# A change to a kernel

A Trainium2 kernel in Tile. Each change is traced through the code before it is run; then its result is given, and at the end why.

## The inputs

From the reference program:

~~~python
D_MODEL = 2048
BATCH = 1
SEQ = 512
DEPTH = 1
PLE_DIM = 256
RMS_EPS = 1e-6
N_HEADS = 16
QK_NOPE_DIM = 128
QK_ROPE_DIM = 64
V_HEAD_DIM = 128
QK_HEAD_DIM = QK_NOPE_DIM + QK_ROPE_DIM
Q_LORA_RANK = 768
KV_LORA_RANK = 512
ROPE_THETA = 10000.0
Q_BLOCK = 128
D_RNN = D_MODEL
RNN_BLOCKS = 16
RNN_BLOCK_DIM = D_RNN // RNN_BLOCKS
CONV_WIDTH = 4
LRU_C = 8.0
PEER_HEADS = 8
N_KEYS = 128
N_EXPERTS = N_KEYS * N_KEYS
PEER_QUERY_DIM = 256
PEER_HALF = PEER_QUERY_DIM // 2
PEER_TOPK = 16
PEER_CHUNK = 128
IN_SPLITS = (Q_LORA_RANK, KV_LORA_RANK, QK_ROPE_DIM, D_RNN, D_RNN, D_MODEL, D_MODEL)
IN_WIDTH = Q_LORA_RANK + KV_LORA_RANK + QK_ROPE_DIM + 2 * D_RNN + 2 * D_MODEL
kernel_name = 'hybrid_mla_rglru_peer_block'
~~~

The reference program's inputs, by name, type and shape:

~~~text
x: float32 [1, 512, 2048]
p: float32 [1, 1, 512, 256]
attn_norm: float32 [1, 2048]
w_in: float32 [1, 2048, 9536]
b_gate: float32 [1, 4096]
q_norm: float32 [1, 768]
w_uq: float32 [1, 768, 3072]
kv_norm: float32 [1, 512]
w_ukv: float32 [1, 512, 4096]
w_attn_o: float32 [1, 2048, 2048]
conv_w: float32 [1, 4, 2048]
conv_b: float32 [1, 2048]
w_rg_a: float32 [1, 16, 128, 128]
b_rg_a: float32 [1, 16, 128]
w_rg_x: float32 [1, 16, 128, 128]
b_rg_x: float32 [1, 16, 128]
lru_lambda: float32 [1, 2048]
w_rnn_o: float32 [1, 2048, 2048]
w_out: float32 [1, 2048, 2048]
ffn_norm: float32 [1, 2048]
w_peer_q: float32 [1, 2048, 2048]
peer_subkeys: float32 [1, 8, 2, 128, 128]
peer_u: float32 [1, 16384, 2048]
peer_v: float32 [1, 16384, 2048]
ple_norm: float32 [1, 2048]
w_ple_gate: float32 [1, 2048, 2048]
w_ple_proj: float32 [1, 256, 2048]
final_norm: float32 [2048]
~~~

## The kernel

This version passes the check below. Parts that the changes do not touch are left out, as marked.

~~~python
from collections import deque
import numpy as np
import concourse.bass as bass
from concourse import mybir
F32 = mybir.dt.float32
F32R = mybir.dt.float32r
I32 = mybir.dt.int32
U32 = mybir.dt.uint32
BF16 = mybir.dt.bfloat16
AF = mybir.ActivationFunctionType
OP = mybir.AluOpType
AX = mybir.AxisListType
PSUM = bass.MemoryType.PSUM
DRAM = bass.MemoryType.DRAM
T = 512
D = 2048
NB = 4
KD = D // 128
H = 16
EPS = 1e-6
NEG = -1.0e30
TD = 384
EG = 4
E0 = 48
TG = 128
# ... lines 26 to 31 stand in the diff
BG_U = 3.2
BG_V = 3.0
BG_V0 = (2.0, 3.4, 3.4, 0.0)
_COLS = {}
_off = 0
for _n, _k in (("attn_norm", 16), ("b_gate", 32), ("q_norm", 6), ("kv_norm", 4), ("conv_w", 64), ("conv_b", 16),
               ("b_rg_a", 16), ("b_rg_x", 16), ("lru_lambda", 16), ("ffn_norm", 16), ("ple_norm", 16),
               ("final_norm", 16)):
    _COLS[_n] = (_off, _k)
    _off += _k
NVEC = _off
def body(tc, A, dbg=None):
    nc = tc.nc
    with (
        tc.tile_pool(name="const", bufs=1) as cp,
        tc.tile_pool(name="gran", bufs=16) as gp,
        tc.tile_pool(name="wts", bufs=2) as wp,
        tc.tile_pool(name="work", bufs=2) as kp,
        tc.tile_pool(name="psum", bufs=2, space=PSUM) as pp,
        tc.tile_pool(name="scratch", bufs=1, space=DRAM) as dp,
        tc.manual_schedule(),
    ):
        Block(tc, A, dbg, cp, gp, wp, kp, pp, dp).run()
class Block:
    def __init__(self, tc, A, dbg, cp, gp, wp, kp, pp, dp):
        self.tc, self.nc, self.A, self.dbg = tc, tc.nc, A, dbg
        self.cp, self.gp, self.wp, self.kp, self.pp, self.dp = cp, gp, wp, kp, pp, dp
        self.bg = deque()
# ... lines 60 to 63 left out
    def gran(self, name, shape=(128, 4, T), dt=F32):
        return self.gp.tile(list(shape), dt, name=name, tag="g8")
    def work(self, name, shape=(128, T), dt=F32):
        return self.kp.tile(list(shape), dt, name=name, tag="w2", bufs=13)
# ... lines 68 to 71 left out
    def bank(self, name):
        return self.pp.tile([128, T], F32, name=name, tag=name, bufs={"acc": 3, "sc": 2, "tr": 2, "sm": 1}[name])
# ... lines 74 to 76 left out
        if self.dbg is not None and name in self.dbg:
            self.nc.sync.dma_start(self.dbg[name], ap)
    def col(self, name, k):
        return self.vec[:, _COLS[name][0] + k:_COLS[name][0] + k + 1]
    def split(self, hi, lo, src):
        self.nc.scalar.activation(hi, src, AF.Copy)
        self.nc.vector.tensor_tensor(lo, src, hi.bitcast(F32), OP.subtract)
    def split_gain(self, hi, lo, src, g):
        self.nc.scalar.activation(hi, src, AF.Copy, scale=g)
        self.nc.vector.scalar_tensor_tensor(lo, src, g, hi.bitcast(F32), op0=OP.mult, op1=OP.subtract)
# ... lines 87 to 89 left out
    def square_sum(self, acc, src, first, eng=None):
        nc = self.nc
        if first:
            nc.scalar.activation(acc, src, AF.Square)
        else:
            sq = self.work("sq")
            nc.scalar.activation(sq, src, AF.Square)
            (eng or nc.vector).tensor_tensor(acc, acc, sq, OP.add)
    def rstd(self, out, acc, dim):
        nc = self.nc
        ps = self.bank("sm")
        accs = acc if isinstance(acc, list) else [acc]
        for tb in range(NB):
            for i, a in enumerate(accs):
                nc.tensor.matmul(ps[:, tb:tb + 1], a[:, tb * 128:(tb + 1) * 128], self.ones[:, 0:1], start=i == 0,
                                 stop=i == len(accs) - 1)
        v = self.small("rv", (128, NB))
        nc.vector.tensor_scalar(v, ps[:, 0:NB], 1.0 / dim, EPS, OP.mult, OP.add)
        r = self.small("rr", (128, NB))
        nc.gpsimd.tensor_tensor(r, v, self.mhalf, OP.pow)
        yield 1.0
        dg = self.work("diag", (128, NB, 128))
        for tb in range(NB):
            nc.vector.tensor_scalar(dg[:, tb], self.ident, r[:, tb:tb + 1], None, op0=OP.mult)
        yield 1.0
        ps = self.bank("sm")
        for tb in range(NB):
            nc.tensor.matmul(ps[:, tb * 128:(tb + 1) * 128], self.ones, dg[:, tb], start=True, stop=True)
        R = self.work("R")
        nc.scalar.activation(R, ps, AF.Copy)
        out.append(R)
        yield 1.0
    def background(self, us):
        self.credit = min(self.credit + us, 4.0) if self.bg else 0.0
        while self.bg and self.credit > 0.0:
            try:
                self.credit -= next(self.bg[0])
            except StopIteration:
                self.bg.popleft()
    def drain(self, flush=True):
        if self.dbg is not None:
            print("drain", [getattr(b, "__name__", b) for b in self.bg], len(self.later))
        while self.bg or (flush and self.later):
            if flush:
                due, self.later = self.later, []
                for x in due:
                    x[1]()
            self.credit = 0.0
            self.background(4.0)
    def defer(self, quarters, fn):
        self.later.append([quarters, fn])
# ... lines 141 to 161 left out
    def split_hi(self, un):
# ... lines 163 to 165 left out
        self.nc.scalar.activation(un["hi"], un["raw"], AF.Copy)
    def split_lo(self, un):
        n = un.get("n", 2048)
        c = int(n * un.get("pool", 0.3))
        for eng, x in ((self.nc.gpsimd, slice(0, c)), (self.nc.vector, slice(c, n))):
            if x.stop > x.start:
                eng.tensor_tensor(un["lo"][:, x], un["raw"][:, x], un["hi"][:, x].bitcast(F32), OP.subtract)
    def run_units(self, units):
        nc = self.nc
        n = len(units)
        for u, un in enumerate(units):
            if u > 0 and "post" in units[u - 1]:
                units[u - 1]["post"]()
# ... lines 179 to 183 left out
            for s in range(4):
# ... lines 185 to 193 left out
                if "step" in un:
                    un["step"](s)
                self.quarter(un.get("bg", 6.0) / 4.0, un.get("rate", 1.0))
        if "post" in units[-1]:
            units[-1]["post"]()
    def proj_unit(self, w, src, post, K=KD, n=T, bank="acc", **kw):
        hold = {}
        def mms(hi, lo):
            ps = hold["ps"] = self.bank(bank)
            wk = kcols(hi, lo, K)
            return chunks(mm_list(ps[:, :n], [(wk[k], src(k)) for k in range(K)]))
        return dict(w=w, mms=mms, post=lambda: post(hold["ps"]), **kw)
    def run(self):
        nc, A = self.nc, self.A
# ... lines 208 to 214 left out
        self.iota = self.const("iota", (128, 128))
        xg = [self.gran("xg") for _ in range(4)]
        nc.sync.dma_start(self.vec, A["vecs"])
        self.load(units[0])
        for g in range(4):
            nc.sync.dma_start(xg[g], A["xT"][:, 4 * g:4 * g + 4])
        self.load(units[1])
        nc.sync.dma_start(self.ident, A["ident"])
        mtmp = self.work("mtmp", (128, 128))
        nc.sync.dma_start(mtmp, A["mask"])
        nc.sync.dma_start(self.iota, A["iota"])
# ... lines 226 to 233 left out
        for g in range(4):
            self.zh.append(self.gran("zh", dt=F32R))
            self.zl.append(self.gran("zl", dt=F32R))
            for j in range(4):
                self.split_gain(self.zh[g][:, j], self.zl[g][:, j], xg[g][:, j], self.col("attn_norm", 4 * g + j))
# ... lines 239 to 241 left out
            for x in {0: (0,), 1: (), 2: (1,), 3: (2, 3)}[g]:
                for j in range(4):
                    eng, acc = (nc.gpsimd, accs[0]) if j < 2 else (nc.vector, accs[1])
                    new = x == 0 and j % 2 == 0
                    sq = acc if new else self.work("sq")
                    if j == 0:
                        eng.tensor_tensor(sq, xg[x][:, j], xg[x][:, j], OP.mult)
                    else:
                        nc.scalar.activation(sq, xg[x][:, j], AF.Square)
                    if not new:
                        eng.tensor_tensor(acc, acc, sq, OP.add)
        nc.vector.tensor_copy(self.ident_r, self.ident)
        nc.vector.tensor_copy(self.mask_r, mtmp)
        self.R = []
        first = units[0].pop("post")
        stats = self.rstd(self.R, accs, D)
        for q in (5, 6, 7):
            self.defer(q, lambda: next(stats))
        self.defer(7, first)
        self.defer(14, lambda: self.bg.append(self.softplus()))
        self.run_units(units)
        nc = self.nc
        R = []
        for _ in self.rstd(R, self.fsum[0], D):
            pass
        for g in range(4):
            for j in range(4):
                d = self.h2[g][:, j]
                gcol = self.col("final_norm", 4 * g + j)
                if j == 3:
                    nc.scalar.activation(d, d, AF.Copy, scale=gcol)
                    nc.gpsimd.tensor_tensor(d, d, R[0], OP.mult)
                else:
                    nc.vector.scalar_tensor_tensor(d, d, gcol, R[0], op0=OP.mult, op1=OP.mult)
            nc.sync.dma_start(A["out"][:, 4 * g:4 * g + 4], self.h2[g])
    def zsrc(self, k):
        return self.zh[k // 4][:, k % 4], self.zl[k // 4][:, k % 4]
    def softplus(self):
        nc = self.nc
        lam = self.vec[:, _COLS["lru_lambda"][0]:_COLS["lru_lambda"][0] + 16]
        self.sp8, self.nsp8 = self.const("sp8", (128, 16)), self.const("nsp8", (128, 16))
        e, y, y2, s = (self.small(n, (128, 16)) for n in ("spe", "spy", "spy2", "sps"))
        nc.scalar.activation(e, lam, AF.Abs)
        nc.scalar.activation(e, e, AF.Exp, scale=-1.0)
        nc.vector.tensor_scalar(y, e, 2.0, None, op0=OP.add)
        nc.vector.reciprocal(y, y)
        nc.vector.tensor_tensor(y, e, y, OP.mult)
# ... lines 289 to 301 left out
    def mixer_units(self):
        nc, A = self.nc, self.A
# ... lines 304 to 312 left out
        lat_units.append(self.proj_unit(A["w_in"][42], self.zsrc, self.kr_post))
        lat_units += [self.lat_unit(0, m, 6, 32, "q_norm", 768) for m in range(6)]
        first = lat_units[0]
        def tables():
            self.rope_g = self.gran("rope_g", (128, 2, T))
            nc.sync.dma_start(self.rope_g[:, 0], A["rope_c"])
            nc.sync.dma_start(self.rope_g[:, 1], A["rope_s"])
            self.lat = [self.gran("lat", dt=F32R) for _ in range(5)]
        first["start"] = tables
        units += lat_units
        units += [self.proj_unit(A["w_in"][43 + m], self.zsrc, self.gate_post(m)) for m in range(32)]
        return units
    def xr_unit(self, grp, g, j):
        nc, A = self.nc, self.A
        m = 4 * g + j
        def post(ps):
# ... lines 329 to 331 left out
            nc.vector.tensor_tensor(xr, ps, self.R[0], OP.mult)
            x_ = grp["xc"][:, j]
            nc.vector.tensor_scalar(x_, xr, self.col("conv_w", 48 + m), self.col("conv_b", m), OP.mult, OP.add)
            for w in (2, 1, 0):
                nc.vector.scalar_tensor_tensor(x_[:, 3 - w:], xr[:, :T - 3 + w], self.col("conv_w", 16 * w + m),
# ... lines 337 to 339 left out
            nc.sync.dma_start(graw, A["w_rg"][m])
            self.defer(0, lambda: self.split(xh, xl, x_))
            def gates():
                gl = self.work("ghl", (128, 2, 256), F32R)
                self.split(gl[:, 0], gl[:, 1], graw)
                self.defer(0, lambda: products(gl))
            def products(gl):
                for q, (dst, b) in enumerate((("rg", "b_rg_a"), ("ig", "b_rg_x"))):
                    pg = self.bank("tr")
                    qs = slice(q * 128, (q + 1) * 128)
                    self.mm3(pg, [((gl[:, 0, qs], gl[:, 1, qs]), (xh, xl))])
                    nc.scalar.activation(grp[dst][:, j], pg, AF.Sigmoid, bias=self.col(b, m))
                if j == 3:
                    self.defer(0, lambda: self.bg.append(self.recurrence(grp, g)))
            self.defer(1, gates)
        return self.proj_unit(A["w_in"][m], self.zsrc, post)
    def yr_unit(self, grp, g, j):
        nc, A = self.nc, self.A
        def post(ps):
            if j == 0:
                grp["yr"] = self.gran("yr")
            nc.vector.tensor_tensor(grp["yr"][:, j], ps, self.R[0], OP.mult)
            if j == 3:
                self.bg.append(self.branch(grp, g))
        return self.proj_unit(A["w_in"][16 + 4 * g + j], self.zsrc, post)
# ... lines 365 to 386 left out
    def branch(self, grp, g):
# ... lines 388 to 394 left out
        self.defer(2, lambda: nc.sync.dma_start(self.y_d[g], yr))
# ... lines 396 to 398 left out
    def lat_unit(self, off, m, K, base, gname, dim):
        nc, A = self.nc, self.A
        def post(ps):
            if m == 0:
                self.lraw = [self.gran("lraw") for _ in range((K + 3) // 4)]
# ... lines 404 to 406 left out
            nc.vector.tensor_tensor(d, ps, self.R[0], OP.mult)
            self.square_sum(self.lsum, d, m == 0)
            if m == K - 1:
                Rl = []
                self.bg.append(self.rstd(Rl, self.lsum, dim))
                self.bg.append(norm(raw, Rl))
        def norm(raw, Rl):
            for k in range(K):
                d = raw[k // 4][:, k % 4]
                nc.vector.tensor_tensor(d, d, Rl[0], OP.mult)
                self.split_gain(self.lat_at(off + k), self.lat_at(10 + off + k), d, self.col(gname, k))
                yield 1.3
        return self.proj_unit(A["w_in"][base + m], self.zsrc, post)
    def rope(self, dst_h, dst_l, src):
# ... lines 421 to 424 left out
        def rest():
            nc.gpsimd.tensor_tensor(sw, sw, self.rope_g[:, 1], OP.mult)
            nc.vector.tensor_tensor(src, src, self.rope_g[:, 0], OP.mult)
            self.defer(0, lambda: rest2())
        def rest2():
            nc.vector.tensor_tensor(src, src, sw, OP.add)
            self.split(dst_h, dst_l, src)
        self.defer(1, rest)
    def kr_post(self, ps):
        self.kpe_h, self.kpe_l = self.work("kpe_h", dt=F32R), self.work("kpe_l", dt=F32R)
        t = self.work("t1")
        self.nc.vector.tensor_tensor(t, ps, self.R[0], OP.mult)
        self.defer(0, lambda: self.rope(self.kpe_h, self.kpe_l, t))
    def gate_post(self, m):
        nc = self.nc
        def post(ps):
            t = self.work("t1")
            nc.vector.tensor_tensor(t, ps, self.R[0], OP.mult)
            nc.scalar.activation(t, t, AF.Sigmoid, bias=self.col("b_gate", m))
            nc.scalar.dma_start(self.gates_d[m], t)
        return post
# ... lines 446 to 456 left out
    def unit_a(self, pair, hp):
        nc = self.nc
        hold = {}
        def mms(hi, lo):
            hold["r"], hold["q"] = self.bank("acc"), self.bank("acc")
# ... lines 462 to 464 left out
        def step(s):
            if s == 2:
                t = self.work("t1")
                nc.scalar.activation(t, hold["r"], AF.Copy)
                qr = pair["qr"] = self.gran("qr", (128, 2, T), F32R)
                self.rope(qr[:, 0], qr[:, 1], t)
        def post():
            qk = pair["qk0"] = self.gran("qk", (128, 4, T), F32R)
            self.split(qk[:, 0], qk[:, 1], hold["q"])
        return dict(w=self.A["w_uq"][hp][:, :1536], n=1536, mms=mms, post=post, step=step, rate=1.0)
    def unit_b(self, pair, hp):
        hold = {}
        def mms(hi, lo):
# ... lines 478 to 480 left out
            hold["k"] = [self.bank("acc"), self.bank("acc")]
# ... lines 482 to 484 left out
            for th in range(2):
                ps = hold["v"][th] = self.bank("acc" if th == 0 else "tr")
                for tb in (2 * th, 2 * th + 1):
                    pairs = []
                    for k in range(4):
                        ch, cl = self.ckv(k)
                        ts = slice(tb * 128, (tb + 1) * 128)
                        vs = slice(1024 + k * 256, 1280 + k * 256)
                        pairs.append(((ch[:, ts], cl[:, ts]), (hi[:, vs], lo[:, vs])))
                    lst = mm_list(ps[:, (tb % 2) * 256:(tb % 2 + 1) * 256], pairs)
                    if tb % 2 == 0:
# ... lines 496 to 499 left out
        def v_split(th):
            vv = pair["vv"]
            ps = hold["v"][th].rearrange("p (b n) -> p b n", b=2)
            self.split(vv[:, 0, 2 * th:2 * th + 2], vv[:, 1, 2 * th:2 * th + 2], ps)
        def step(s):
            if s == 1:
                self.split(pair["qk0"][:, 2], pair["qk0"][:, 3], hold["k"][0])
            if s == 2:
                qk = pair["qk1"] = self.gran("qk", (128, 4, T), F32R)
                self.split(qk[:, 2], qk[:, 3], hold["k"][1])
            if s == 3:
                v_split(0)
        def post():
            v_split(1)
            self.attn.append([0, self.attend(pair, hp, 0)])
        return dict(w=self.A["w_ukv"][hp], mms=mms, post=post, step=step, rate=1.5)
    def unit_c(self, pair, hp):
        def post(ps):
            self.split(pair["qk1"][:, 0], pair["qk1"][:, 1], ps)
            self.attn.append([0, self.attend(pair, hp, 1)])
        return self.proj_unit(self.A["w_uq"][hp][:, 1536:], self.cq, post, K=6, n=T, rate=0.5) | {"n": 768}
    def attend(self, pair, hp, j):
# ... lines 522 to 524 left out
        hb = slice(64 * j, 64 * j + 64)
        P = []
        pg = self.gran("pg", (128, 2048))
        def scores(i):
            n = (i + 1) * 128
            qs = slice(i * 128, n)
            ps = self.bank("sc")
# ... lines 532 to 537 left out
            for z, (o, a, b) in enumerate(mms):
# ... lines 539 to 550 left out
        def transposed(kb):
            ps = self.bank("tr")
# ... lines 553 to 557 left out
            self.split(ph[:, :n], pl[:, :n], ps[:, :n])
            return ph[:, :n], pl[:, :n]
        def values(kb, pt):
            vh, vl = (vv[:, x, kb, j * 128:(j + 1) * 128] for x in range(2))
            for z, (a, b) in enumerate(((vh, pt[0]), (vh, pt[1]), (vl, pt[0]))):
# ... lines 563 to 578 left out
        po = self.bank("sm")
# ... lines 580 to 594 left out
        nc.scalar.activation(t, po, AF.Copy)
        nc.scalar.dma_start(self.o_d[2 * hp + j], t)
    def out_units(self):
        nc, A = self.nc, self.A
        self.mix_d = self.dram("mix_d", (16, 128, T))
        self.h1_d = self.dram("h1_d", (128, 16, T))
        self.pp_d = self.dram("pp_d", (128, 16, T))
        Y, O, Mh = ([], []), ([], []), ([], [])
        M, self.h1 = [], []
        hsum, self.R2 = [], []
# ... lines 605 to 611 left out
        def y_split():
            for k in range(KD):
                t = self.work("yt")
                nc.sync.dma_start(t, self.y_d[k // 4][:, k % 4])
                self.split(*grow(Y, k, "yhl"), t)
        def o_split():
            for k in range(KD):
# ... lines 619 to 621 left out
                self.split(*grow(O, k, "ohl"), t)
                yield 4.0
        def m_split(ks):
            for k in ks:
                self.split(*grow(Mh, k, "mhl"), M[k // 4][:, k % 4])
        def rnn_unit(m):
            hold = {}
            def start():
                if m == 0:
                    y_split()
                if m == 3:
                    self.bg.append(o_split())
                hold["g"] = self.work("gt")
                nc.sync.dma_start(hold["g"], self.gates_d[16 + m])
            def post(ps):
                g = hold["g"]
                nc.vector.tensor_tensor(g, ps, g, OP.mult)
                self.defer(1, lambda: nc.sync.dma_start(self.mix_d[m], g))
            return self.proj_unit(A["w_rnn_o"][m], lambda k: pair_at(Y, k), post, start=start)
        def attn_unit(m):
            hold = {}
            def start():
                if m == 0:
                    self.drain()
# ... lines 646 to 650 left out
            def post(ps):
# ... lines 652 to 656 left out
            return self.proj_unit(A["w_attn_o"][m], lambda k: pair_at(O, k), post, start=start)
        def out_unit(m):
            def start():
                if m % 4 == 0:
                    self.h1.append(self.gran("h1"))
                    nc.sync.dma_start(self.h1[-1], A["xT"][:, m:m + 4])
                if m == 12:
                    pr = self.gran("pr", (128, 2, T))
                    self.psp = self.gran("psp", (128, 4, T), F32R)
                    nc.sync.dma_start(pr, A["pT"])
                    self.defer(6, lambda: self.split(self.psp[:, 0:2], self.psp[:, 2:4], pr))
            def post(ps):
# ... lines 669 to 672 left out
                self.square_sum(hsum[0], d, m == 0)
                if m % 4 == 3:
                    g = m // 4
                    self.dump("h1_%d" % g, self.h1[g])
                    self.defer(1, lambda: nc.sync.dma_start(self.h1_d[:, 4 * g:4 * g + 4], self.h1[g]))
                if m == 15:
                    self.bg.append(self.rstd(self.R2, hsum[0], D))
                    self.bg.append(self.make_z2())
            return self.proj_unit(A["w_out"][m], lambda k: pair_at(Mh, k), post, start=start)
        def pp_unit(half):
            hold = []
            def mms(hi, lo):
                parts = []
                for j in range(8):
                    w = kcols(hi[:, 256 * j:256 * j + 256], lo[:, 256 * j:256 * j + 256], 2)
                    ps = self.bank("acc") if j % 4 < 3 else self.bank("tr")
                    hold.append(ps)
                    lst = mm_list(ps, [(w[k], (self.psp[:, k], self.psp[:, 2 + k])) for k in range(2)])
                    parts.append(lst)
                return [parts[0] + parts[1], parts[2] + parts[3], parts[4] + parts[5], parts[6] + parts[7]]
            def evac(j):
                t = self.work("pp")
                nc.scalar.activation(t, hold[j], AF.Copy)
                nc.scalar.dma_start(self.pp_d[:, 8 * half + j], t)
            def step(s):
                evac(2 * s)
                evac(2 * s + 1)
            return dict(w=A["w_ple_proj"][half], mms=mms, step=step, bg=12.0)
        return ([rnn_unit(m) for m in range(16)] + [attn_unit(m) for m in range(16)]
                + [out_unit(m) for m in range(16)] + [pp_unit(0), pp_unit(1)])
    def make_z2(self):
        nc = self.nc
        self.z = ([], [])
        def normed(k):
            d = self.h1[k // 4][:, k % 4]
            (nc.gpsimd if k % 3 == 2 else nc.vector).tensor_tensor(d, d, self.R2[0], OP.mult)
            if k % 4 == 0:
                self.z[0].append(self.gran("z2h", dt=F32R))
                self.z[1].append(self.gran("z2l", dt=F32R))
            nc.scalar.activation(self.z2(k)[0], d, AF.Copy, scale=self.col("ffn_norm", k))
        def low(k):
            zh, zl = self.z2(k)
            nc.vector.scalar_tensor_tensor(zl, self.h1[k // 4][:, k % 4], self.col("ffn_norm", k), zh.bitcast(F32),
                                           op0=OP.mult, op1=OP.subtract)
        for k in range(KD + 1):
            if k < KD:
                normed(k)
            if k > 0:
                low(k - 1)
            yield 1.1
        self.kh, self.kl = self.gran("kh", (128, 2048), F32R), self.gran("kl", (128, 2048), F32R)
        kraw = self.gran("kraw", (128, 2048))
        nc.sync.dma_start(kraw, self.A["subkeys"])
        self.split(self.kh, self.kl, kraw)
        yield 2.3
    def z2(self, k, lo=0):
        return self.z[0][k // 4][:, k % 4, lo:], self.z[1][k // 4][:, k % 4, lo:]
    def peer_units(self):
        nc, A = self.nc, self.A
        self.S = []
        units = [self.q_unit(m) for m in range(16)]
        ng = 128 // EG
        nl = E0 // EG
        self.g_d = self.dram("g_d", (ng, 128, TD // TG, EG, TG))
        self.a_d = self.dram("a_d", (nl, 128, EG, TD))
        self.wcur, self.nxt, self.accs, self.sums = {}, {}, [], []
        self.h2, self.eh, self.el, self.av, self.xn, self.slotT = [], [], [], [], [], []
        lag = [self.u_unit(i2) for i2 in range(E0)]
        def begin_bg():
# ... lines 742 to 748 stand in the diff
                units += [self.u_unit(g * EG + e) for e in range(EG)]
            units += [self.v_unit(g, c) for c in range(4)]
        return units
    def top16(self, vals, ov, oi):
        nc = self.nc
        n = vals.shape[1]
        c = 0.09 + n / 960.0
        alt = self.work("alt", (128, 256))[:, :n]
        nc.vector.max(ov[:, 0:8], vals)
# ... lines 758 to 763 left out
    def route(self, m):
# ... lines 765 to 772 left out
        for tb in range(NB):
            yield from self.top16(self.S[m // 4][:, m % 4, tb * 128:(tb + 1) * 128], tops[:, tb, m], topi[:, tb, m])
            if m % 2:
                cand = self.work("cand", (128, 16, 16))
                nc.vector.tensor_tensor(cand, tops[:, tb, m - 1].unsqueeze(2).to_broadcast([128, 16, 16]),
                                        tops[:, tb, m].unsqueeze(1).to_broadcast([128, 16, 16]), OP.add)
                yield 0.35
                yield from self.top16(cand.rearrange("p a b -> p (a b)"), self.best[:, tb, m // 2],
                                      self.bidx[:, tb, m // 2])
    def q_unit(self, m):
        nc = self.nc
        def post(ps):
            qh, ql = self.work("th", dt=F32R), self.work("tl", dt=F32R)
            self.split(qh, ql, ps)
            self.defer(0, lambda: scores(qh, ql))
        def scores(qh, ql):
            ps = self.bank("tr")
            for tb in range(NB):
                ts = slice(tb * 128, (tb + 1) * 128)
                ms = slice(m * 128, (m + 1) * 128)
                self.mm3(ps[:, ts], [((qh[:, ts], ql[:, ts]), (self.kh[:, ms], self.kl[:, ms]))])
            if m % 4 == 0:
                self.S.append(self.gran("S"))
            nc.scalar.activation(self.S[-1][:, m % 4], ps, AF.Copy)
            self.defer(0, lambda: self.bg.append(self.route(m)))
        return self.proj_unit(self.A["w_peer_q"][m], self.z2, post, bg=BG_Q, pool=m > 1)
    def make_xn(self):
        nc = self.nc
        self.xn.append(self.gran("xn", (128, D)))
        for q in range(4):
            ps = self.bank("sm")
            for j in range(4):
                zh, zl = self.z2(4 * q + j)
                nc.tensor.matmul(ps[:, j * 128:(j + 1) * 128], zh[:, :128], self.ident_r, start=True, stop=False)
                nc.tensor.matmul(ps[:, j * 128:(j + 1) * 128], zl[:, :128], self.ident_r, start=False, stop=True)
            nc.scalar.activation(self.xn[0][:, q * 512:(q + 1) * 512], ps, AF.Copy)
            yield 0.5
    def lookup(self, tb):
        nc = self.nc
        if tb == 0:
            self.ix0, self.gat0 = self.small("ix0", (128, 128), I32), self.small("gat0", (128, 128))
        half = self.work("half", (128, 2, 128), U32)
        b2 = self.bidx[:, tb].rearrange("p h s -> p (h s)")
        nc.vector.tensor_scalar(half[:, 0], b2, 4, None, op0=OP.logical_shift_right)
        nc.vector.tensor_scalar(half[:, 1], b2, 15, None, op0=OP.bitwise_and)
        halff = self.work("halff", (128, 2, 128))
        nc.vector.tensor_copy(halff, half)
        topf = self.work("topf", (128, 8, 2, 16))
        nc.vector.tensor_copy(topf.rearrange("p h c k -> p (h c k)"), self.topi[:, tb].rearrange("p m k -> p (m k)"))
        ei = self.work("ei", (128, 2, 8, 16))
        yield 1.0
        for c in range(2):
            eq = self.gran("eq", (128, 8, 16, 16))
            nc.vector.tensor_tensor(
                eq.rearrange("p h s k -> p (h s) k"),
                halff[:, c].unsqueeze(2).to_broadcast([128, 128, 16]),
                self.iota[:, 0:16].unsqueeze(1).to_broadcast([128, 128, 16]), OP.is_equal)
            yield 2.2
            nc.vector.tensor_tensor(eq, eq, topf[:, :, c].unsqueeze(2).to_broadcast([128, 8, 16, 16]), OP.mult)
# ... lines 832 to 835 left out
        gf = self.gat0 if tb == 0 else self.work("gt", (128, 128))
        gt = gf.rearrange("p (h s) -> p h s", h=8)
        best = self.best[:, tb]
        nc.vector.tensor_tensor(gt, best, best[:, :, 0:1].to_broadcast([128, 8, 16]), OP.subtract)
# ... lines 840 to 842 left out
        nc.vector.tensor_reduce(gs, gt, AX.X, OP.add)
        nc.vector.reciprocal(gs, gs)
        nc.vector.tensor_tensor(gt, gt, gs.unsqueeze(2).to_broadcast([128, 8, 16]), OP.mult)
        yield 0.6
        if tb == 0:
            ef = self.work("ef", (128, 128))
            nc.vector.scalar_tensor_tensor(ef, e2[:, 0], 128.0, e2[:, 1], op0=OP.mult, op1=OP.add)
            nc.vector.tensor_copy(self.ix0, ef)
            self.dump("idx0", self.ix0)
            self.dump("gat0", gf)
            yield 0.4
        else:
            if tb == 1:
                self.slotT = [self.work("slot%d" % c, (128, TD)) for c in range(3)]
            ps = self.bank("sm")
            for c, src in enumerate((e2[:, 0], e2[:, 1], gf)):
                nc.tensor.transpose(ps[:, c * 128:(c + 1) * 128], src, self.ident)
            for c in range(3):
                nc.scalar.activation(self.slotT[c][:, (tb - 1) * 128:tb * 128], ps[:, c * 128:(c + 1) * 128], AF.Copy)
            yield 0.5
    def gate_matrix(self):
        nc = self.nc
        sl = self.slotT
        def hots(t0):
            at, bt = self.work("at", (128, 4, 128)), self.work("bt", (128, 4, 128))
            nc.vector.tensor_tensor(at, self.iota.unsqueeze(1).to_broadcast([128, 4, 128]),
                                    sl[0][:, t0:t0 + 4].unsqueeze(2).to_broadcast([128, 4, 128]), OP.is_equal)
            for k in range(4):
                nc.vector.tensor_scalar(bt[:, k], self.iota, sl[1][:, t0 + k:t0 + k + 1], sl[2][:, t0 + k:t0 + k + 1],
                                        OP.is_equal, OP.mult)
            return at, bt
        wait = deque()
        stage = []
        for b in range(TD // 4 + 2):
            if b < TD // 4:
                wait.append(hots(4 * b))
            if b >= 2:
                at, bt = wait.popleft()
                t0 = 4 * (b - 2)
                tc_, ti = t0 // TG, t0 % TG
                if ti == 0:
                    stage = [self.gran("stage", (128, NI, TG)) for _ in range(128 // NI)]
                ps = self.bank("sc").rearrange("p (k n) -> p k n", k=4)
                for k in range(4):
                    nc.tensor.matmul(ps[:, k], at[:, k], bt[:, k], start=True, stop=True)
                for q, sg in enumerate(stage):
                    nc.scalar.activation(sg.rearrange("p i t -> p t i")[:, ti:ti + 4],
# ... lines 890 to 901 stand in the diff
        av, xn = self.av[0], self.xn[0]
        dots, act, steps, rows = {}, {}, [], {}
        for g in range(128 // GS + 1):
            if g < 128 // GS:
                steps += [("u", s) for s in range(g * GS, (g + 1) * GS)]
            if g > 0:
                steps += [("v", s) for s in range((g - 1) * GS, g * GS)]
        n = 0
        for m, (kind, s) in enumerate(steps):
            while n < len(steps) and n - m < self.nrow:
                rows[n] = self.gran("row", (128, D))
                nc.gpsimd.indirect_dma_start(out=rows[n], out_offset=None, in_=self.A["peer_" + steps[n][0]],
# ... lines 914 to 934 left out
    def residual0(self):
        nc = self.nc
        for q in range(4):
            ps = self.bank("sm")
# ... lines 939 to 941 left out
            d = self.h2[q][:, :, :128]
            nc.vector.tensor_tensor(d, ps.rearrange("p (j t) -> p j t", j=4), d, OP.add)
            yield 0.6
            for j in range(4):
                d = self.h2[q][:, j, 128:]
                nc.vector.tensor_tensor(d, self.yacc(4 * q + j), d, OP.add)
                yield 0.5
    def last_add(self, k, ps):
        d = self.h2[k // 4][:, k % 4, 128:]
        self.nc.vector.tensor_tensor(d, ps, d, OP.add)
    def residual(self, k):
# ... lines 953 to 958 left out
        d = self.h2[k // 4][:, k % 4]
        self.split_gain(self.eh[-1][:, k % 4], self.el[-1][:, k % 4], d, self.col("ple_norm", k))
        self.square_sum(self.sums[0], d, k == 0, eng=nc.gpsimd)
    def yacc(self, d):
        if not self.accs:
            self.accs = [self.gran("yacc", (128, 5, TD)) for _ in range(3)] + [self.work("yacc15", (128, 1, TD))]
        return self.accs[d // 5][:, d % 5]
    def w_tile(self, t, e):
        hi, lo = self.work("wh", (128, TD), F32R), self.work("wl", (128, TD), F32R)
        self.split(hi, lo, t)
        self.wcur[e] = (hi, lo)
    def u_unit(self, i2):
        nc = self.nc
        hold = {}
        lag = i2 < E0
        def start():
            if not lag:
                gt = hold["gt"] = self.work("gtile", (128, TD))
                nc.sync.dma_start(gt.rearrange("p (c t) -> p c t", t=TG), self.g_d[i2 // EG, :, :, i2 % EG])
            if i2 == 128 - EG + 1:
                self.drain()
                for q in range(4):
                    self.h2.append(self.gran("h2"))
                    nc.sync.dma_start(self.h2[q], self.h1_d[:, 4 * q:4 * q + 4])
                self.bg.append(self.residual0())
        def post(ps):
            t = self.work("ga", (128, TD))
            nc.scalar.activation(t, ps[:, :TD], AF.Gelu_apprx_tanh)
            if lag:
                nc.scalar.dma_start(self.a_d[i2 // EG, :, i2 % EG], t)
            else:
                self.gate(t, hold["gt"])
                self.w_tile(t, i2 % EG)
        return self.proj_unit(self.A["u_t"][i2], lambda k: self.z2(k, 128), post, n=TD, bank="tr", start=start,
                              bg=BG_LAG if lag else BG_U, pool=1 if lag else POOL) | {"n": 2048}
    def fetch_gates(self, g, es):
        for e in es:
            gt = self.work("gtile", (128, TD))
            self.nc.sync.dma_start(gt.rearrange("p (c t) -> p c t", t=TG), self.g_d[g, :, :, e])
            self.nxt[g, e] = gt
    def fetch_acts(self, g):
        ta = self.gran("acts", (128, EG, TD))
        self.nc.sync.dma_start(ta, self.a_d[g])
        self.nxt[g] = [ta[:, e] for e in range(EG)]
    def gate(self, t, gt):
        self.nc.vector.tensor_tensor(t, t, gt, OP.mult)
    def gate_lagging(self, g):
        for e in range(EG):
            self.gate(self.nxt[g][e], self.nxt.pop((g, e)))
    def v_unit(self, g, c):
        nc = self.nc
        hold = {}
        nl, last = E0 // EG, 128 // EG - 1
        def mms(hi, lo):
            out = []
            hold["ps"] = [self.bank("acc" if d < 3 else "sc") for d in range(4)]
            order = [(d, e) for d in range(4) for e in range(EG)]
            if c == 0:
                order = [(d, e) for e in range(EG) for d in range(2)] + order[8:]
            for d, e in order:
                vs = slice(e * 512 + d * 128, e * 512 + (d + 1) * 128)
                wh, wl = self.wcur[e]
                out += [[hold["ps"][d][:, :TD], a, b, False, False]
                        for a, b in ((hi[:, vs], wh), (hi[:, vs], wl), (lo[:, vs], wh))]
                out[-3][3] = e == 0
                out[-1][4] = e == EG - 1
            return chunks(out)
        def add(d):
            k = 4 * c + d
            if g == last:
                self.last_add(k, hold["ps"][d][:, :TD])
                return
            y = self.yacc(k)
            if g == 0:
                nc.scalar.activation(y, hold["ps"][d][:, :TD], AF.Copy)
            else:
                nc.vector.tensor_tensor(y, hold["ps"][d][:, :TD], y, OP.add)
        def step(s):
            if s > 0:
                add(s - 1)
            if g == last and 4 * c + s >= 2:
                self.residual(4 * c + s - 2)
            if g + 1 < nl:
                if s == 2 and c in (0, 1):
                    self.fetch_gates(g + 1, (2 * c, 2 * c + 1))
                if s >= 2 and c == 3:
# ... lines 1045 to 1056 stand in the diff
            if g == nl:
                self.nrow = NROW
            if g < nl and c == 0:
                for e in (2, 3):
                    self.w_tile(self.nxt[g][e], e)
                self.nxt.pop(g)
            if g + 1 < nl:
                if c == 1:
                    self.fetch_acts(g + 1)
                if c == 3:
                    self.gate_lagging(g + 1)
            if g == last and c == 0:
                self.drain()
        def post():
# ... lines 1071 to 1074 left out
        return dict(w=self.A["v_t"][g, c], mms=mms, post=post, step=step, start=start, bg=BG_V0[c] if g < nl else BG_V,
                    pool=POOL)
    def ple_units(self):
        nc = self.nc
        self.Rp, self.fsum = [], []
        def e_unit(m):
            hold = {}
            def start():
                hold["pp"] = self.work("ppt")
                nc.sync.dma_start(hold["pp"], self.pp_d[:, m])
                if m == 0:
                    self.defer(2, lambda: self.bg.append(self.rstd(self.Rp, self.sums[0], D)))
            def post(ps):
                if m == 0:
                    self.drain()
                    self.fsum.append(self.work("ssum"))
                t = self.work("t1")
                nc.vector.tensor_tensor(t, ps, self.Rp[0], OP.mult)
                nc.scalar.activation(t, t, AF.Sigmoid)
                nc.vector.tensor_tensor(t, hold["pp"], t, OP.mult)
                d = self.h2[m // 4][:, m % 4]
                if m % 4 == 0:
                    self.dump("h2_%d" % (m // 4), self.h2[m // 4])
                nc.vector.tensor_tensor(d, d, t, OP.add)
                self.square_sum(self.fsum[0], d, m == 0)
            return self.proj_unit(self.A["w_ple_gate"][m],
                                  lambda k: (self.eh[k // 4][:, k % 4], self.el[k // 4][:, k % 4]), post, start=start)
        return [e_unit(m) for m in range(16)]
def mm_list(ps, pairs):
    out = []
    for (ah, al), (bh, bl) in pairs:
        out += [[ps, ah, bh, False, False], [ps, ah, bl, False, False], [ps, al, bh, False, False]]
    out[0][3] = True
    out[-1][4] = True
    return out
def chunks(lst, n=4):
    q = (len(lst) + n - 1) // n
    return [lst[i * q:(i + 1) * q] for i in range(n)]
def kcols(hi, lo, K):
    return [(hi[:, k * 128:(k + 1) * 128], lo[:, k * 128:(k + 1) * 128]) for k in range(K)]
def _cols_to_tiles(w, order):
    K = w.shape[0] // 128
# ... lines 1117 to 1123 left out
def layouts(inp):
# ... lines 1125 to 1137 left out
    tiles = []
# ... lines 1139 to 1144 left out
    tiles = []
# ... lines 1146 to 1153 left out
    for n in ("w_attn_o", "w_rnn_o", "w_out", "w_peer_q", "w_ple_gate"):
# ... lines 1155 to 1164 left out
    for n in _COLS:
        v = a[n] if n == "final_norm" else a[n][0]
# ... lines 1167 to 1169 left out
    half = 32
    inv = (np.float32(1.0) / (np.float32(10000.0) ** (np.arange(half, dtype=np.float32) / np.float32(half)))).astype(np.float32)
# ... lines 1172 to 1177 left out
    o["iota"] = np.ascontiguousarray(np.broadcast_to(r(128).astype(np.float32), (128, 128)))
    return o
def kernel(**inputs):
# ... lines 1181 to 1192 left out
    return np.ascontiguousarray(out.transpose(2, 1, 0)).reshape(1, T, D)
~~~

## The check

Each version is built for the chip and then run in the instruction-level simulator with its race detector on. The run must end, and the outputs must be finite and agree with the reference within bounds. A version can fail by a data race, a semaphore race, a deadlock, NaN or inf, wrong values, a read of memory that it has not written, or a refusal by the build. The simulator fills memory that was never written with NaN and refuses most reads of bytes that still belong to an earlier tile. Tile gives a tile its slot at its first write; tiles of one tag take their slots in the order in which the code first writes them, while other ready work may be reordered; a deadlock over slots is found when the kernel is built. The race detector takes semaphore waits and drains, with what follows from them, as order. Queue order serves between TensorE's matmuls and transposes, except in the row-tile case below; on another engine it does not order a compute instruction's write after an earlier compute instruction's read, whatever the distance. It also counts as data races, when nothing orders them, two engines on one PSUM bank and 32-partition quadrant, reads included; two matmuls from different row tiles of one tiling mode into one bank and quadrant; and two Pool instructions in which different Q7 cores both read or both write the same 16 partitions, the cores being counted from each operand's start partition. A wait on an engine's compute instruction covers its earlier compute instructions. Most reads of SBUF or PSUM bytes last written under another tensor's name are refused, padding included.

## Change 1, to the kernel above

~~~diff
--- before.py
+++ after.py
@@ -26,6 +26,7 @@
 NI = 16
 GS = 8
 POOL = 0.375
+ST = 3
 NROW = 3
 BG_Q = 8.5
 BG_LAG = 7.0
@@ -742,7 +743,14 @@
             for tb in range(NB):
                 self.bg.append(self.lookup(tb))
             self.bg.append(self.gate_matrix())
+        def first_gated(s):
+            if s == 1:
+                self.drain(0 not in self.nxt)
+                self.gate_lagging(0)
+            if s >= 2:
+                self.w_tile(self.nxt[0][s - 2], s - 2)
         lag[2]["start"] = begin_bg
+        lag[-1]["step"] = first_gated
         units += lag
         for g in range(ng):
             if g >= nl:
@@ -890,12 +898,18 @@
                                          ps[:, :, q * NI:(q + 1) * NI], AF.Copy)
                 if ti == TG - 4:
                     for q, sg in enumerate(stage):
-                        self.defer(2 * q, lambda q=q, sg=sg, tc_=tc_: nc.scalar.dma_start(
-                            self.g_d[q * NI // EG:(q + 1) * NI // EG, :, tc_].rearrange("g p e t -> p g (e t)"),
-                            sg.rearrange("p (g e) t -> p g (e t)", e=EG)))
+                        self.defer(ST * q, self.store_gates(q, sg, tc_))
                     if tc_ < TD // TG - 1:
                         yield 32.0
             yield 1.7
+    def store_gates(self, q, sg, tc_):
+        def run():
+            self.nc.scalar.dma_start(self.g_d[q * NI // EG:(q + 1) * NI // EG, :, tc_].rearrange("g p e t -> p g (e t)"),
+                                     sg.rearrange("p (g e) t -> p g (e t)", e=EG))
+            if q == 0 and tc_ == TD // TG - 1:
+                self.fetch_gates(0, range(EG))
+                self.fetch_acts(0)
+        return run
     def gathered(self):
         nc = self.nc
         self.av.append(self.gran("av", (128, D)))
@@ -1045,12 +1059,6 @@
                     self.w_tile(self.nxt[g + 1][s - 2], s - 2)
         def start():
             if g == 0 and c == 0:
-                self.drain(False)
-                self.fetch_gates(0, range(EG))
-                self.fetch_acts(0)
-                self.gate_lagging(0)
-                for e in (0, 1):
-                    self.w_tile(self.nxt[0][e], e)
                 self.nrow = NROW - 1
                 self.bg.append(self.make_xn())
                 self.bg.append(self.gathered())
~~~

### Trace

1. The diff, hunk by hunk.
 - Constant `ST = 3` is added.
 - `first_gated` becomes the `step` of the last lagging unit (i2 = 47). At s = 1 it drains and gates group 0. At s = 2 and 3 it makes the `wh`/`wl` pairs for e = 0 and 1 (tag w2, 13 slots).
 - In `gate_matrix` the store delay of stage q goes from `2 * q` to `ST * q` quarters. This touches eight `stage` tiles of tag g8 (16 slots) and DRAM `g_d`.
 - `store_gates` also fetches gates and acts of group 0 after the store q = 0, tc_ = 2. This touches four `gtile` (w2), one `acts` (g8), and DRAM `g_d` and `a_d`.
 - `v_unit(0,0).start` loses its drain, its fetches, `gate_lagging(0)` and two `w_tile` calls.

2. Does the closure bind the right values? `self.store_gates(q, sg, tc_)` passes all three as arguments, so each `run` has its own. The access patterns equal the old lambda's.

3. Is everything in group 0 written before the fetch? `fetch_gates(0, ...)` reads `self.g_d[0, :, :, e]` for tc 0, 1 and 2. Group 0 lies in q = 0, whose slice is `0:4`. Its stores are deferred by 0 quarters for each tc_, and the tc_ = 2 store is emitted in the same `run`, just above the fetch. The load goes out on the sync queue and the store on the scalar queue. They share the DRAM tile `g_d`, so Tile's tracked read-after-write dependency puts a completion wait between them. `a_d[0]` is written by the posts of units 0 to 3, far earlier. The data order holds.

4. Are the names present at their reads? `fetch_gates` sets `nxt[0, e]` and `fetch_acts` sets `nxt[0]`. If the matrix is unfinished at s = 1, `0 not in self.nxt` is true and the drain flushes both `bg` and `later`, which reaches the fetch. Then `gate_lagging(0)` pops the four gates, s = 2 uses `nxt[0][0]`, and s = 3 uses `nxt[0][1]`. `v_unit(0,0).start` makes e = 2 and 3 and pops `nxt[0]`. All four `wcur` entries exist before that unit's products if start precedes mms; the lines that call start are left out.

5. Tag w2. At the fetch the last `at`/`bt` have been consumed and `slotT` has had its last read. Four gtiles plus a `ga` or two sit under 13 slots. The gtiles are last read at s = 1, before the `wh`/`wl` pairs are made. Closed by `self.nxt.pop((g, e))` ahead of the `w_tile` calls.

6. Tag g8 around the matrix. Live tiles are four `z2h` and four `z2l`, since the `u_unit` source is `self.z2(k, 128)` until the end. That makes 8. `for _ in range(128 // NI)` gives 128/16 = 8 stages. The sum is 16 of `bufs=16`. `kh`, `kl`, `S` and `eq` have passed their last readers by then. So when block tc_ = 1 begins, its eight new stages need all eight slots of block 0, and each of those is released only by its store.

7. When is the last store of block 0 issued? Call Q0 the quarter in which ti = 124 is processed. Old delays were 0, 2, ..., 14. New delays are 0, 3, 6, 9, 12, 15, 18, 21. The body of `quarter` is left out; a delay of 21 quarters is taken as at least 21 calls.

8. When is the first write of block 1? The generator yields 32.0 and then 1.7 before the next `b`. A lagging unit passes `bg=BG_LAG`, so 7.0/4 = 1.75 per quarter. With credit c0 in (0, 1.75] before the yield, the credit after n quarters is c0 - 32 + 1.75n.
 - n = 18 gives c0 - 0.5, positive if c0 > 0.5.
 - n = 19 gives c0 + 1.25, always positive.
 - The 1.7 yield can cost one more quarter, so the first write comes at Q0+18 to Q0+20.
 The old 14 lay safely before that. The new 21 lies after it. At Q0+20 at most, q = 7 of block 0 has not been stored.

9. Is that boundary inside the lagging units? From lag[2] there are about 46 * 4 = 184 quarters, worth about 322 of credit. Lookups cost roughly 67. Block 0 costs about 34 * 1.7 = 58. Even with some routes queued in front, the first boundary falls near quarter 70 and the second near 120. Both run at 1.75 per quarter, and no drain lies between.

10. What happens at that write? The `for q, sg in enumerate(stage)` loop writes all eight new stages by `nc.scalar.activation` in one trip. Eight z tiles and one unsent stage hold 9 slots, so 7 are free and the eighth new stage finds none. Its activation waits for the release of the old q = 7 stage. That release hangs on an `nc.scalar.dma_start` emitted later on the same Activation queue. ScalarE's queue is strict FIFO, as the Trainium skill states, and the DMA's issue stands behind the blocked activation. Neither can go first.

11. Could a reorder save it? The store's data are ready, so a scheduler free to hoist it would break the cycle. The body runs under `tc.manual_schedule()`, and the code paces its emission by quarters (`yield 32.0` against a longest delay of 14), which points to code order being kept on a queue. This remains the main uncertainty.

12. `acts` at the end of block 2. It is fetched just after the q = 0 store, so it takes that stage's slot: 8 z + 7 stages + 1 = 16. It fits.

13. Early v units. z 8, acts 1, `yacc` 3, `xn` 1, `av` 1 and two rows make 16. Stages of block 2 stay up to 21 quarters past the matrix end. If the matrix ended within the last five lagging units, `self.drain(False)` would leave those stores pending. The estimate puts the end near quarter 155, so this is a second, less certain squeeze on the same tag.

14. Weighing. The moved fetch and gating are ordered and named correctly, so no race or stale read is in view. The fault met first is the slot cycle on g8 at the first block boundary: a store at 21 quarters or more against a first write at 20 or fewer, with exactly 16 slots. The forecast is a deadlock over slots, found at the build.

Verdict before the run: it deadlocks (chance of passing: 32 in 100).

### Result

The version deadlocked.

~~~text
DeadlockException: Deadlock detected!
Tile stage_15879 (needed by I-15892, InstActivation from kernel.py::897) is waiting for a slot of tag 'g8' of pool 'gran' (bufs=16); all of that tag's slots are held by stage_14515, stage_15872, stage_15873, stage_15874, stage_15875, stage_15876, stage_15877, stage_15878, z2h_11596, z2h_11628, z2h_11660, z2h_11724, z2l_11597, z2l_11629, z2l_11661, z2l_11725.
Tile wraw_16099 (needed by I-16100, InstDMACopy from kernel.py::162) is waiting for a slot of tag 'wraw' (without tag= or offset=, a tile's tag is its name) of pool 'wts' (bufs=2); all of that tag's slots are held by wraw_15833, wraw_15961.
Tile sc_15944 (needed by I-15945, InstMatmult from kernel.py::895) is waiting for a slot of tag 'sc' (without tag= or offset=, a tile's tag is its name) of pool 'psum' (bufs=2); all of that tag's slots are held by sc_15880, sc_15912.
If the tiles on a line above must be live at the same time, raise bufs= for their tag or give some of them another tag.
  line 1197, in kernel: with _tile.TileContext(nc) as tc:
~~~

## Trying a fix

Step 10 found it: stage_15879 is the eighth new stage, waiting on g8 behind stage_15872 to stage_15878, eight z2 tiles and unsent stage_14515. `ST = 3` defers that last store 21 quarters; the boundary lasts at most 20. Restoring 14 adds no delay to the matrix's end.

~~~diff
--- before.py
+++ after.py
@@ -27,5 +27,5 @@
 GS = 8
 POOL = 0.375
-ST = 3
+ST = 2
 NROW = 3
 BG_Q = 8.5
~~~

The last store of a block again comes 14 quarters after its matrix step, ahead of the first write at 18 to 20, so all eight stages can be released in time. The early fetch and the gating in unit 47 stay. They now hold four `gtile` and one `acts` for longer, and the `acts` follows the q = 0 stage: 8 + 7 + 1 = 16. A late matrix end or a tight w2 tag remains the risk; passing is likely. Chance of passing: 84 in 100.

The patched version passed the check.

The build now ends and the check passes, which confirms the slot cycle; the patched version was not run on a chip. The patch cures the fault and gives up the wider spacing of the stores. A longer pause than `yield 32.0` is another place, untried here, at the price of a later matrix end. The forecast's "first write at 18 to 20" should read 19 or 20, as the 1.7 yield rules out 18. The store's count of 14 quarters guesses that the left-out `quarter` counts delays by one.

## Why change 1 failed

When a full tag is refilled and each queue keeps code order, the last use that frees a slot must not be held, on its own queue or through another, behind the write that needs the slot. Here the store and the write both go out on the scalar queue, and the store came later. The rule comes from the code, which runs under `tc.manual_schedule()`, and from the message. Before the change, `2 * q` put a block's last store at 14 quarters, inside the pause of 19 or 20.

On a chip. The build stops while the instructions are being ordered, so no program exists and nothing reaches a chip.

The trace in hindsight. The forecast was right, by the true cause. Steps 6, 7, 8 and 10 decided it.

Step 8, "Q0+18 to Q0+20", is too wide. At 18 quarters the credit is at most 1.25, below the 1.7 yield, so the write comes at 19 or 20.

Step 13, "near quarter 155", is false on step 9's own figures. Block 2 costs 32 + 32 * 1.7 = 86.4, about 49 quarters after 120, so near 169. A 21-quarter store would then outlast the 184 quarters, which makes that second squeeze likelier; no run tested it. The patched version, with 14, does not fail by it.

Steps 7 and 8 rested on the unprinted `quarter`, and step 9 on estimates. The message settles step 11's doubt about reordering and step 6's slot count.

To carry over. When a change lengthens the delay of stores that free a full tag's slots, compare the longest delay with the fewest quarters before the next block's first write. Do it at the background rate in force there, under a manual schedule.
